# A change to a kernel

A Trainium2 kernel in raw Bass. Each change is traced through the code before it is run; then its result is given, and at the end why.

## The inputs

From the reference program:

~~~python
D_MODEL = 1024
BATCH = 1
SEQ = 512
DEPTH = 1
N_META = 16
GRID_W = 64
NA_WIN_ROWS = 8
NA_WIN_COLS = 16
NA_HEADS = 8
NA_HEAD_DIM = 64
NA_WIDTH = NA_HEADS * NA_HEAD_DIM
GLA_HEADS = 4
GLA_DK = 64
GLA_DV = 128
GLA_KW = GLA_HEADS * GLA_DK
GLA_VW = GLA_HEADS * GLA_DV
GLA_GATE_RANK = 16
GLA_GATE_TAU = 16.0
GLA_CHUNK = 64
MIX_WIDTH = NA_WIDTH + GLA_VW
IN_COLS = 3 * NA_WIDTH + 2 * GLA_KW + 2 * GLA_VW + 2 * GLA_GATE_RANK
D_FF = 2816
CONV_W = 3
RMS_EPS = 1e-6
N_HEADS = 8
HEAD_DIM = 64
ATTN_WIDTH = N_HEADS * HEAD_DIM
IDX_HEADS = 8
IDX_DIM = 64
TOPK_MAX = 256
Q_BLOCK = 128
CONV_CH = 512
CONV_WIDTH = 31
D_FF_2 = -(-8 * D_MODEL // (3 * 256)) * 256
N_MOD = 6
EPS = 1e-6
_drawn_inputs = setup_inputs
def setup_inputs(seed=0):
    out = dict(first_inputs(seed))
    for name, value in second_inputs(seed + 1).items():
        if name != "x":
            out[name + "_2"] = value
    return out
def setup_inputs(seed=0):
    import zlib
    import numpy as np
    out = dict(_drawn_inputs(seed))
    spreads = {}
    factors = {'ffn_conv_b': 3.201,
     'norm_mix_g_2': 8.0,
     'b_dw_2': 23.913,
     'conv_ln_g_2': 37.753,
     'conv_ln_b_2': 39.032,
     'norm_ffn_g_2': 8.0,
     'b_ada_2': 4.335,
     'norm_final_g_2': 7.697}
    for name, (base, spread) in spreads.items():
        noise = np.random.default_rng([zlib.crc32(name.encode()), seed]).standard_normal(out[name].shape)
        drawn = base * np.exp(spread * noise) if base else spread * noise
        out[name] = __import__('jax').numpy.asarray(drawn.astype(out[name].dtype))
    for name, factor in factors.items():
        out[name] = (out[name] * factor).astype(out[name].dtype)
    return out
~~~

## The kernel

This version passes the check below. Parts that the changes do not touch are left out, as marked.

~~~python
import numpy as np
import concourse.bass as bass
from concourse import mybir
from contextlib import ExitStack
F32 = mybir.dt.float32
F32R = mybir.dt.float32r
I32 = mybir.dt.int32
ALU = mybir.AluOpType
ACT = mybir.ActivationFunctionType
AX = mybir.AxisListType
P = 128
D = 1024
KD = D // P
# ... lines 14 to 18 left out
NA_H, DH = 8, 64
GLA_H, DK, DV, CHUNK = 4, 64, 128, 64
# ... lines 21 to 29 left out
FT = T - FT0
# ... lines 31 to 35 left out
ADA_EARLY = 40
VECS = [("mix_pre", 8), ("na_gain", 4), ("gate_bias", 4), ("gla_gain", 1), ("mix_post", 8),
        ("ffn_pre", 8), ("cw", 44 * CONVF), ("cb", 44), ("ffn_post", 8),
        ("mix2", 8), ("w_dw", 4 * CONV_W), ("b_dw", 4), ("ln_g", 4), ("ln_b", 4), ("ffn2", 8),
        ("b_ada", 48), ("final", 8), ("c", 8), ("eps", 1)]
# ... lines 41 to 46 left out
UNITS = [("z", 1), ("q_gl", 2), ("k_gl", 2), ("v_gl", 4), ("mixed", 16), ("w_o", 8), ("ffn_in", 2 * JF), ("ffn_out", 24),
# ... lines 48 to 55 left out
T0 = {}
_at = 0
for _n, _w in UNITS:
    T0[_n] = _at
    _at += {"ffn_out": 8, "ffn_out2": 0, "proj2": 16, "out2": 0}.get(_n, _w)
# ... lines 61 to 67 left out
def na_places(a):
    c0, W = na_window(a)
    body, meta = (META, 0) if a < 2 else (0, 8 * W)
    bias = (0, 272, 288, 688)[a]
    return c0, W, body, meta, bias
# ... lines 73 to 89 left out
def ada_by(j):
    return min(ADA_EARLY, ADA_RING + 5 * j // 3)
# ... lines 92 to 95 left out
def build(nc, wstream, ada, hT, vecs, consts, masks, scanm, bias, up, out):
    ctx = ExitStack()
    with ctx:
# ... lines 99 to 117 left out
        ones = sb("ones", [P, P], at); at += 512
# ... lines 119 to 122 left out
        def v(name, k=0, n=1):
            return vec[:, VCOL[name] + k:VCOL[name] + k + n]
# ... lines 125 to 175 left out
        S = sb("S", [P, 2, NCHUNK, 2, DV], arena(GATES))
# ... lines 177 to 223 left out
        rb = sb("rb", [P, 512], arena(117888))
        rbc = sb("rbc", [P, 8, 64], arena(45568))
        S2 = sb("S2", [P, 4, SEQ], arena(76928))
        pt2 = [sb("pt2a", [P, 2, SEQ], arena(85120)), sb("pt2b", [P, 2, SEQ], arena(16896))]
        sq4 = sb("sq4", [P, 2, T], arena(76928))
        ub4 = sb("ub4", [P, 2, T], arena(81152))
        rstd4 = sb("rstd4", [P, T], arena(85376))
        dtab = sb("dtab", [P, 896], arena(89216))
        caus = sb("caus", [P, P], arena(92800))
        ah = sb("ah", [P, 4, SEQ], arena(93312), F32R)
        al = sb("al", [P, 4, SEQ], arena(101504), F32R)
        v2T = sb("v2T", [P, 4, SEQ], arena(93312))
        wi2T = sb("wi2T", [72, SEQ], arena(101504))
        lnt = sb("lnt", [P, 4, SEQ], arena(109696))
        lnr = sb("lnr", [P, SEQ], arena(117888))
        res = sb("res", [P, KD, SEQ], U_AT)
        G = ctx.enter_context(nc.psum_tensor("G", [P, 2, 2, 512], F32))
        B4 = ctx.enter_context(nc.psum_tensor("B4", [P, 4, 512], F32))
        def norm_halves(W):
            return (1, W) if W <= 512 else (2, W // 2)
        ROWS4 = [(0, META + SEQ // 2), (META + SEQ // 2, SEQ // 2)]
        NORMS = {"mix_pre": (0, T), "mix_post": (1, FT), "ffn_pre": (2, FT), "ffn_post": (3, SEQ),
                 "mix2": (4, SEQ), "ffn2": (5, SEQ), "final": (6, SEQ)}
        ADDED = ("mix_pre", "mix_post", "ffn_post", "ffn2", "final")
        HALVED = ("mix_post", "ffn_post", "ffn2", "final")
        HW = SEQ // 2
        HALF_SQUARED = {"mix_post": 2, "ffn_post": 6, "ffn2": 11, "final": 14}
        MIX2_ROOT = 9
        EARLY = 3
        STEPS = [(k, 0, HW) for k in range(EARLY)] + [(k, HW, HW) for k in range(EARLY)] + [(k, 0, SEQ) for k in range(EARLY, KD)]
        SPLITS = {"mix_pre": 0, "mix": 8, "ffn_pre": 16, "mix2": 24, "ffn2": 24 + len(STEPS)}
        GLA_FIRST = (4, 5, 6, 7, 0, 1, 2, 3)
        def added_before(norm):
            i = ADDED.index(norm)
            return (KD - 2) * i + (1 if i else 0)
        def normed_bank(i):
            return G[:, (1 - (T0["out2"] + KD - 1) + i) % 2, 1, :]
        def unadded(norm):
            return sum(1 for n, (r, _w) in NORMS.items() if n not in ADDED and r < NORMS[norm][0])
# ... lines 263 to 268 stand in the diff
        @block.sync
        def _(sp):
            sp.dma_start(vec[:, 0:KD], vecs[:, 0:KD]).then_inc(s["pre_in"], 16)
            def load_h(k):
                sp.dma_start(h[:, k, :], hT[:, k, :]).then_inc(s[f"h_in{k % 4}"], 16)
            def load_unit(n):
                if n >= RING:
                    sp.wait_ge(s["unit_used"], n - RING + 1)
                sp.dma_start(raw[:, n % RING, :], wstream[n, :, :]).then_inc(s[f"unit_in{n % RING}"], 16)
            load_unit(0)
            load_h(0)
            load_unit(1)
            load_h(1)
            load_h(2)
            for k in range(3, KD):
                sp.wait_ge(s[f"h_in{(k - 3) % 4}"], 16 * ((k - 3) // 4) + 16)
                load_h(k)
            sp.dma_start(vec[:, KD:NVEC], vecs[:, KD:NVEC]).then_inc(s["vec_in"], 16)
            sp.dma_start(ones[:, :], consts[:, P:2 * P]).then_inc(s["ones_in"], 16)
            sp.wait_ge(s["h_in1"], 32)
            load_unit(2)
            sp.dma_start(upt[:, :], up).then_inc(s["up_in"], 16)
            sp.dma_start(scan_keep[:, :, :], scanm).then_inc(s["gla_in"], 16)
            load_unit(3)
            sp.wait_ge(s["unit_in2"], 16)
            sp.dma_start(ident[:, :], consts[:, 0:P]).then_inc(s["ident_in"], 16)
            sp.dma_start(gmask[:, :, :], masks).then_inc(s["gmask_in"], 16)
            for hp in range(2):
                sp.dma_start(biasn[:, hp, :, :], bias[:, hp, :, :]).then_inc(s[f"bias_in{hp}"], 16)
            def load_ada(x):
                i = x % ADA_RING
                if x >= ADA_RING:
                    sp.wait_ge(s["ada_used"], x - ADA_RING + 1)
                elif x == 4:
                    sp.wait_ge(s["ylow_done"], JF)
                sp.dma_start(ada_in[i][:, :], ada[x, :, :]).then_inc(s[f"ada_in{i}"], 16)
            def load_late(k):
                if k >= 2:
                    sp.wait_ge(s["ada_used"], ADA_EARLY + k - 1)
                sp.dma_start(ada_late[k % 2][:, :], ada[ADA_EARLY + k, :, :]).then_inc(s[f"ada_late{k % 2}"], 16)
            for n in range(RING, NUNIT):
                load_unit(n)
                j = n - U0["ffn_out"] - RING + 1
                if j == 0:
                    for x in range(ADA_RING):
                        load_ada(x)
                elif j >= 1:
                    for x in range(ada_by(j - 1), ada_by(j)):
                        load_ada(x)
                j = n - U0["ffn_in2"] - RING
                if j >= 0 and j % 4 == 0 and j < 4 * KD:
                    load_late(j // 4)
            for half in range(2):
                for k in range(0, KD, 2):
                    sp.wait_ge(s["res_done"], KD * half + k + 2)
                    sp.dma_start(out[:, k:k + 2, HW * half:HW * half + HW], res[:, k:k + 2, HW * half:HW * half + HW])\
                        .then_inc(s["stored"], 16)
            sp.wait_ge(s["stored"], 16 * KD)
        @block.gpsimd
        def _(pool):
            pool.memset(warm[:, :], 1.0).then_inc(s["warm_in"], 1)
            pool.wait_ge(s["unit_split"], 2)
            for n in range(2, NUNIT):
                i = n % RING
                pool.wait_ge(s["unit_hi"], n + 1)
                pool.tensor_tensor(wlo[:, i, :], raw[:, i, :], whi[:, i, :].bitcast(F32), ALU.subtract)\
                    .then_inc(s["unit_split"], 1)
        @block.tensor
        def _(pe):
            def keep_running(n, w=ones, u=vec):
                for _i in range(n):
                    pe.matmul(B4[:, 3, 256:512], w[:, 0:P], u[:, 0:256], start=True, stop=True)
            def sum_first():
                pe.wait_ge(s["act_step"], 2)
                pe.wait_ge(s["gate_low"], 1)
                for x in range(2):
                    for part in range(2):
                        last = pe.matmul(B4[:, x, 0:T // 2], ones_r[:, :], sum1[:, part, x * (T // 2):(x + 1) * (T // 2)],
                                         start=(part == 0), stop=(part == 1))
                last.then_inc(s["ss_ps"], 1)
            def sum_half(norm, half):
                r, W = NORMS[norm]
                sq, _ub, acc = scratch(norm)
# ... lines 352 to 363 stand in the diff
                nh, hw = norm_halves(W)
                pe.wait_ge(s["sq_done"], KD * r + k + 1)
                for x in range(nh):
                    last = pe.matmul(B4[:, x, 0:hw], ones[:, :], scratch(norm)[0][:, k % 2, x * hw:(x + 1) * hw],
                                     start=(k == 0), stop=(k == KD - 1))
                last.then_inc(s["sq_used"], 1)
            def split_ready(group, k):
                pe.wait_ge(s["ulo_done"], SPLITS[group] + k + 1)
            def unit_ready(n):
                pe.wait_ge(s["unit_split"], n + 1)
            def residual_free(name, c):
                if c >= 2:
                    pe.wait_ge(s["h_done"], KD * (2 if name == "out2" else 3) + c - 1)
                else:
                    tile_free(T0[name] + c)
            def tile_free(t, at_least=2):
                pe.wait_ge(s["evac_done"], t - 1)
            def product(dst, slot, blocks, hi, lo, off, W, first=True, last=True, ready=None, halves=None):
                nh, hw = norm_halves(W)
                halves = halves or [(x * hw, hw) for x in range(nh)]
                for i, (b, k) in enumerate(blocks):
                    if ready:
                        ready(b)
                    for j, (w, u) in enumerate(((whi, hi), (whi, lo), (wlo, hi))):
                        for x, (x0, xw) in enumerate(halves):
                            ins = pe.matmul(dst[:, x, 0:xw], w[:, slot, b * P:(b + 1) * P],
                                            u[:, k, off + x0:off + x0 + xw],
                                            start=(first and i == 0 and j == 0),
                                            stop=(last and i == len(blocks) - 1 and j == 2))
                return ins
            def fm_tile(n, t, off=0, W=T, halves=None, order=range(KD)):
                unit_ready(n)
                if t >= 2:
                    tile_free(t)
                hi, lo = (xhi, xlo) if W == SEQ else (uhi, ulo)
                product(G[:, t % 2], n % RING, [(k, k) for k in order], hi, lo, off, W, halves=halves)\
                    .then_inc(s["unit_used"], 1)
            def two_tiles(n, t, ready, hi=uhi, lo=ulo, off=0, W=T, halves=None, order=range(KD)):
                for i, k in enumerate(order):
# ... lines 403 to 429 left out
            def half_tile(dst, n, half):
                unit_ready(n)
                ins = product(dst, n % RING, [(k, k) for k in range(4 * half, 4 * half + 4)], uhi, ulo, 0, T,
# ... lines 433 to 556 left out
            for hh in range(GLA_H):
# ... lines 558 to 560 left out
                for x in range(2):
                    bank = G[:, 1, x, 0:T // 2] if hh == 2 else B4[:, 2 * (hh % 3 % 2) + x, 0:T // 2]
                    last = pe.matmul(bank, ones[:, :], gsq[:, hh, x * (T // 2):(x + 1) * (T // 2)],
# ... lines 564 to 682 left out
                    meta_turn()
            W2 = U0["w_o"]
            def mixed_blocks(x, blocks, first, last):
                for i, k in enumerate(blocks):
                    split_ready("mix", k - 4 if k >= 4 else k + 4)
                    ins = product(G[:, 1 - x], (W2 + x) % RING, [(k, k)], uhi, ulo, FT0, FT,
                                  first=(first and i == 0), last=(last and i == len(blocks) - 1))
                return ins
            unit_ready(W2 + 1)
            pe.wait_ge(s["meta_kept"], 1)
            mixed_blocks(1, (4, 5, 6, 7), True, False)
            pe.wait_ge(s["na_s"], 16)
            pe.wait_ge(s["na_acc"], 3)
            for x in range(2):
                pe.matmul(B4[:, x, 0:T // 2], ones[:, :], accn[:, x * (T // 2):(x + 1) * (T // 2)], start=True, stop=False)
            pe.wait_ge(s["na_sq"], 4)
            pe.matmul(B4[:, 0, META:T // 2], ones[:, :], sqn[:, 1, META:T // 2], start=False, stop=True)
            pe.matmul(B4[:, 1, 0:T // 2], ones[:, :], sqn[:, 1, T // 2:T], start=False, stop=True).then_inc(s["na_ss"], 1)
            unit_ready(W2)
            pe.wait_ge(s["na_div"], 4)
            mixed_blocks(0, (4, 5, 6, 7), True, False)
            for k in range(4):
                for x in range(2):
                    last = mixed_blocks(x, (k,), False, k == 3)
                    if k == 3:
                        last.then_inc(s["unit_used"], 1)
            for i in range(2, 7):
                fm_tile(U0["w_o"] + i, T0["w_o"] + i, FT0, FT, order=GLA_FIRST)
            n, t, hw = U0["w_o"] + 7, T0["w_o"] + 7, FT // 2
            unit_ready(n)
            tile_free(t)
            product(G[:, t % 2, 0:1], n % RING, [(k, k) for k in GLA_FIRST], uhi, ulo, FT0, hw).then_inc(s["tile_half"], 1)
            product(G[:, t % 2, 1:2], n % RING, [(k, k) for k in GLA_FIRST[:4]], uhi, ulo, FT0 + hw, hw, last=False)
            sum_half("mix_post", 0)
            product(G[:, t % 2, 1:2], n % RING, [(k, k) for k in GLA_FIRST[4:]], uhi, ulo, FT0 + hw, hw, first=False)\
                .then_inc(s["unit_used"], 1)
            sum_half("mix_post", 1)
            pe.wait_ge(s["vec_in"], 16)
            keep_running(9)
# ... lines 722 to 728 stand in the diff
                else:
                    two_tiles_by_steps(U0[name], T0[name], group)
                for i in range(2, 2 * JF):
                    fm_tile(U0[name] + i, T0[name] + i, 0, W)
            def ffn_out(name, before_tile):
                before = 0 if name == "ffn_out" else JF
                def part_ready(k):
                    pe.wait_ge(s["ylow_done"], before + k + 1)
                for c in range(KD - 1):
                    t = T0[name] + c
                    for x in range(3):
                        n = U0[name] + 3 * c + x
                        unit_ready(n)
                        if x == 0:
                            before_tile(t)
                        ks = range(BLK * x, min(BLK * (x + 1), JF))
                        product(G[:, t % 2], n % RING, [(k - BLK * x, k) for k in ks], yhi, ylo, 0, SEQ,
                                first=(x == 0), last=(x == 2), ready=(lambda i: part_ready(BLK * x + i)) if c == 0 else None).then_inc(s["unit_used"], 1)
                    if name == "ffn_out" and c in (3, 5):
                        mod_turned((c - 3) // 2, ada_acc[(c - 3) // 2], B4[:, 2:4, :])
                t, norm = T0[name] + KD - 1, "ffn_post" if name == "ffn_out" else "final"
                for half in range(2):
                    for x in range(3):
                        n = U0[name] + 3 * (KD - 1) + x
                        if half == 0:
                            unit_ready(n)
                            if x == 0:
                                before_tile(t)
                        blocks = [(k - BLK * x, k) for k in range(BLK * x, min(BLK * (x + 1), JF))]
                        if half == 1 and x == 0:
                            if name == "ffn_out2":
                                pe.wait_ge(s["mod_read"], 4)
                            product(G[:, t % 2, 1:2], n % RING, blocks[:4], yhi, ylo, HW, HW, last=False)
                            if name == "ffn_out":
                                pe.wait_ge(s["ada_used"], KD * 3)
                                pe.wait_ge(s["mod_read"], 2)
                                for k in range(4):
                                    mod_chunk(2, ada_acc[2], k)
                            sum_half(norm, 0)
# ... lines 768 to 776 left out
            def mod_turned(part, acc, banks):
                pe.wait_ge(s["ada_used"], KD * (part + 1))
                if part == 1:
                    pe.wait_ge(s["mod_read"], 1)
                for k in range(KD):
                    last = pe.transpose(banks[:, k // 4, (k % 4) * P:(k % 4 + 1) * P], acc[:, k * P:(k + 1) * P], ident[:, :])
                last.then_inc(s["mod_ps"], 1)
            def mod_part(part, acc):
                pe.wait_ge(s["ada_used"], KD * (part + 1))
                for k in range(KD):
                    mod_chunk(part, acc, k)
            def mod_chunk(part, acc, k):
                last = pe.matmul(B4[:, 3, KD * part + k:KD * part + k + 1],
                                 acc[:, k * P:(k + 1) * P], ones[:, 0:1], start=True, stop=True)
                if k == KD - 1:
                    last.then_inc(s["mod_ps"], 1)
            ffn_in("ffn_in", "ffn_pre", FT)
            ffn_out("ffn_out", tile_free)
            def mix2_sums(half):
                r = NORMS["mix2"][0]
                for k in range(KD):
# ... lines 798 to 801 left out
                    last = pe.matmul(B4[:, half, 0:HW], ones[:, :], sqh[:, half, k, :], start=(k == 0), stop=(k == KD - 1))
# ... lines 803 to 807 left out
            pe.wait_ge(s["ada_used"], KD * 4)
# ... lines 809 to 838 left out
            for e in range(24):
# ... lines 840 to 853 left out
                if e == 7:
                    pe.wait_ge(s["ln_added"], 3)
                    pe.matmul(G[:, 1, 1, :], ones[:, :], lnt[:, 0, :], start=True, stop=True).then_inc(s["ln_ps"], 1)
                if e == 15:
                    pe.wait_ge(s["wi2_done"], 1)
                    pe.wait_ge(s["ln_added"], 6)
                    pe.matmul(G[:, 0, 1, :], ones[:, :], lnt[:, 0, :], start=True, stop=True).then_inc(s["ln_ps"], 1)
# ... lines 861 to 966 left out
            ffn_out("ffn_out2", lambda t: residual_free("ffn_out2", t - T0["ffn_out2"]))
        @block.scalar
        def _(act):
            rounded = [0]
            def hi_through(n):
                while rounded[0] <= min(n, NUNIT - 1):
                    m = rounded[0]
                    act.wait_ge(s[f"unit_in{m % RING}"], 16 * (m // RING) + 16)
                    act.activation(whi[:, m % RING, :], raw[:, m % RING, :], ACT.Copy).then_inc(s["unit_hi"], 1)
                    rounded[0] += 1
            def ln_and_exp():
                nc.scalar.preload_act_table_set("natural_log_exp_and_others")
            def square(norm, k, src):
                r, W = NORMS[norm]
                depth = square_depth(norm)
                if k >= depth:
                    if norm in ADDED:
                        act.wait_ge(s["sq_added"], added_before(norm) + k + 1 - depth)
                    else:
                        act.wait_ge(s["sq_used"], KD * unadded(norm) + k - 1)
                act.activation(scratch(norm)[0][:, k % depth, 0:W], src, ACT.Square).then_inc(s["sq_done"], 1)
            def root(norm):
                r, W = NORMS[norm]
                nh, hw = norm_halves(W)
                rstd = scratch(norm)[2]
                if norm in ADDED:
                    act.wait_ge(s["ss_ps"], ADDED.index(norm) + 1)
                else:
                    act.wait_ge(s["sq_used"], KD * (unadded(norm) + 1))
                act.activation(rstd[:, 0:W].rearrange("p (x w) -> p x w", x=nh), B4[:, 0:nh, 0:hw], ACT.Ln,
                               bias=v("eps"), scale=1.0 / D).then_inc(s["ln_done"], 1)
                act.wait_ge(s["ln_done"], r + 1)
                act.activation(rstd[:, 0:W], rstd[:, 0:W], ACT.Exp, scale=-0.5).then_inc(s["rstd_done"], 1)
            def square_half(norm, half, src):
                depth = square_depth(norm)
                if half == 0:
                    act.wait_ge(s["sq_added"], added_before(norm) + KD - depth)
                hw = NORMS[norm][1] // 2
                act.activation(scratch(norm)[0][:, (KD - 1) % depth, hw * half:hw * half + hw], src, ACT.Square)\
                    .then_inc(s["half_step" if half == 0 else "sq_done"], 1)
            def root_half(norm, half, dst=None):
                r, W = NORMS[norm]
# ... lines 1009 to 1015 stand in the diff
                else:
                    act.wait_ge(s["ln_done"], r + 1)
                    if norm == "ffn2":
                        act.wait_ge(s["u_done"], len(STEPS) + EARLY)
                act.activation(rstd if dst is None else dst, rstd, ACT.Exp, scale=-0.5)\
                    .then_inc(s["half_step" if half == 0 else "rstd_done"], 1)
            def high_step(norm, i):
                k, c0, w = STEPS[i]
                shift = mod[:, k:k + 1] if norm == "mix2" else mod[:, 24 + k:25 + k]
                act.wait_ge(s["u_done"], len(STEPS) * {"mix2": 0, "ffn2": 1}[norm] + i + 1)
                act.activation(xhi[:, k, c0:c0 + w], normed_bank(i)[:, 0:w], ACT.Identity, bias=shift)\
                    .then_inc(s["uhi_done"], 1)
            def mix2_root(half):
                rstd = rstd4[:, HW * half:HW * half + HW]
                act.wait_ge(s["sq_used"], KD + half + 1)
                act.activation(rstd, B4[:, half, 0:HW], ACT.Ln, bias=v("eps"), scale=1.0 / D)\
                    .then_inc(s["half_step" if half == 0 else "ln_done"], 1)
                if half == 0:
                    act.wait_ge(s["half_step"], MIX2_ROOT)
                else:
                    act.wait_ge(s["ln_done"], NORMS["mix2"][0] + 1)
                    act.wait_ge(s["u_done"], EARLY)
                act.activation(B4[:, 2, HW * half:HW * half + HW], rstd, ACT.Exp, scale=-0.5)\
                    .then_inc(s["half_step" if half == 0 else "rstd_done"], 1)
            def tile_ready(n):
                act.wait_ge(s["unit_used"], n + 1)
            def evac(name, i, dst, func=ACT.Copy, rows=P, W=T, ahead=RING - 1, **kw):
                n, t = U0[name] + i, T0[name] + i
                nh, hw = norm_halves(W)
                tile_ready(n)
                act.activation(dst.rearrange("p (x w) -> p x w", x=nh), G[0:rows, t % 2, 0:nh, 0:hw], func, **kw)\
                    .then_inc(s["evac_done"], 1)
                hi_through(n + ahead)
            ln_and_exp()
            act.wait_ge(s["pre_in"], 16)
            hi_through(0)
            for k in range(KD):
                act.wait_ge(s[f"h_in{k % 4}"], 16 * (k // 4) + 16)
                act.activation(uhi[:, k, :], h[:, k, :], ACT.Copy, scale=v("mix_pre", k)).then_inc(s["uhi_done"], 1)
# ... lines 1055 to 1059 left out
            act.activation(ones_r[:, :], ones[:, :], ACT.Copy).then_inc(s["act_step"], 1)
# ... lines 1061 to 1069 left out
            def gate_log(j):
# ... lines 1071 to 1076 left out
                act.activation(te[:, b, :], te[:, b, :], ACT.Exp, scale=-1.0).then_inc(s["act_step"], 1)
                act.wait_ge(s["act_step"], 4 + 2 * j + 2)
                act.activation(te[:, b, :], te[:, b, :], ACT.Ln, bias=1.0).then_inc(s["gate_ln"], 1)
            def gate_exp(j):
                act.wait_ge(s["gate_b"], 2 * j + 1)
                act.activation(qdec[:, j, :], kend[:, j, :], ACT.Exp, scale=1.0 / 16).then_inc(s["gate_eb"], 1)
                act.activation(kinv[:, j, :], kend[:, j, :], ACT.Exp, scale=-1.0 / 16).then_inc(s["gate_eb"], 1)
                ends = (META - 1, META + CHUNK - 1) if j < 2 else (0, META)
                act.activation(dec[:, j, 0:1], kend[:, j, ends[0]:ends[0] + 1], ACT.Exp, scale=1.0 / 16)
                act.activation(dec[:, j, 1:NCHUNK], kend[:, j, ends[1]:ends[1] + CHUNK * (NCHUNK - 2) + 1:CHUNK], ACT.Exp,
                               scale=1.0 / 16)
                act.wait_ge(s["gate_b"], 2 * j + 2)
                act.activation(tx[:, j, :], tx[:, j, :], ACT.Exp, scale=1.0 / 16).then_inc(s["gate_ed"], 1)
# ... lines 1090 to 1140 left out
            for hh in range(GLA_H):
                act.wait_ge(s["gss_ps"], hh + 1)
                bank = G[:, 1, :, 0:T // 2] if hh == 2 else B4[:, 2 * (hh % 3 % 2):2 * (hh % 3 % 2) + 2, 0:T // 2]
                act.activation(grs[:, hh, :].rearrange("p (x w) -> p x w", x=2), bank, ACT.Ln,
                               bias=v("eps"), scale=1.0 / DV).then_inc(s["gln_done"], 1)
# ... lines 1146 to 1149 left out
            def na_exp(st):
# ... lines 1151 to 1155 left out
                for par in range(2):
                    act.activation(sc[:, st % 3, par, 0:8 * W + META], sc[:, st % 3, par, 0:8 * W + META], ACT.Exp,
                                   bias=nmx[:, 2 * (st % 3) + par:2 * (st % 3) + par + 1],
# ... lines 1159 to 1177 left out
            for st in range(18):
# ... lines 1179 to 1187 left out
                if st == 0:
                    act.activation(grs[:, :, :], grs[:, :, :], ACT.Exp, scale=-0.5).then_inc(s["grs_done"], 1)
                if st in (3, 7):
                    act.wait_ge(s["na_s"], st + 1)
                    hp = st // 4 + 2
                    act.dma_start(biasn[:, hp % 2, :, :], bias[:, hp, :, :]).then_inc(s[f"bias_in{hp % 2}"], 16)
# ... lines 1194 to 1220 left out
            act.activation(rstdn[:, :].rearrange("p (x w) -> p x w", x=2), B4[:, 0:2, 0:T // 2], ACT.Ln,
                           bias=v("eps"), scale=1.0 / 512).then_inc(s["na_ln"], 1)
            act.wait_ge(s["na_ln"], 1)
            act.activation(rstdn[:, :], rstdn[:, :], ACT.Exp, scale=-0.5).then_inc(s["na_rstd"], 1)
# ... lines 1225 to 1235 left out
            for half in range(2):
                cols = slice(FT // 2 * half, FT // 2 * (half + 1))
# ... lines 1238 to 1242 left out
                act.activation(m1[:, 7, cols], G[:, t % 2, half, 0:FT // 2], ACT.Copy)\
# ... lines 1244 to 1246 left out
            for k in range(KD):
                act.wait_ge(s["h_done"], k + 1)
                square("ffn_pre", k, h[:, k, FT0:T])
                act.activation(uhi[:, k, 0:FT], h[:, k, FT0:T], ACT.Copy, scale=v("ffn_pre", k)).then_inc(s["uhi_done"], 1)
            root("ffn_pre")
# ... lines 1252 to 1265 left out
            for c in range(KD - 1):
                t = T0["ffn_out"] + c
                hi_through(U0["ffn_out"] + 3 * c + RING)
                act.wait_ge(s["unit_used"], U0["ffn_out"] + 3 * c + 3)
                act.activation(m2[:, c, :], G[:, t % 2, 0, :], ACT.Copy).then_inc(s["evac_done"], 1)
                act.wait_ge(s["evac_done"], t + 1)
                hi_through(U0["ffn_out"] + 3 * c + RING + 1)
                square("ffn_post", c, m2[:, c, :])
            t = T0["ffn_out"] + KD - 1
# ... lines 1275 to 1282 left out
            for half in range(2):
                cols = slice(HW * half, HW * half + HW)
                if half == 0:
                    act.wait_ge(s["tile_half"], HALVED.index("ffn_post") + 1)
                else:
                    act.wait_ge(s["unit_used"], U0["ffn_out"] + 3 * KD)
                square_half("ffn_post", half, G[:, t % 2, half, 0:HW])
                act.activation(m2[:, KD - 1, cols], G[:, t % 2, half, 0:HW], ACT.Copy)\
# ... lines 1291 to 1296 left out
                root_half("ffn_post", half, (B4[:, 2, 0:HW], G[:, t % 2, 0, 0:HW])[half])
                if half == 0:
                    act.wait_ge(s["ada_used"], ADA_EARLY)
# ... lines 1300 to 1333 left out
            for i in range(4):
                evac("q2", i, q2[:, i, :], W=SEQ)
                if i == 1:
                    act.wait_ge(s["wi2_ps"], 1)
                    act.activation(wi2[:, :, :], G[:, 0, 1, 0:32].rearrange("p (a n) -> p a n", a=4), ACT.Copy,
                                   scale=8 ** -0.5).then_inc(s["wi2_done"], 1)
            for i in range(2):
                evac("k2", i, k2[:, i, :], W=SEQ)
            for e in range(24):
                b = 1 + e // 8
                act.wait_ge(s["idx_ps"], e + 1)
                act.activation(B4[:, e % 4, 0:P * (b + 1)], B4[:, e % 4, 0:P * (b + 1)], ACT.Relu, scale=64 ** -0.5)\
# ... lines 1346 to 1356 left out
                if e == 17:
                    act.wait_ge(s["ln_ps"], 2)
                    act.activation(lnr[:, :], G[:, 0, 1, :], ACT.Ln, bias=v("eps"), scale=1.0 / CONV_CH)\
                       .then_inc(s["lnv_read"], 1)
                    act.wait_ge(s["lnv_read"], 1)
                    act.activation(lnr[:, :], lnr[:, :], ACT.Exp, scale=-0.5).then_inc(s["lnr_done"], 1)
                if e == 21:
                    for j in range(4):
                        act.wait_ge(s["lnx_done"], j + 1)
                        act.activation(lnt[:, j, :], cacc[:, j, :], ACT.Silu, bias=v("ln_b", j)).then_inc(s["silu_done"], 1)
# ... lines 1367 to 1371 left out
            def exp2(r):
# ... lines 1373 to 1376 left out
                for par in range(2):
                    i = 2 * (r % 2) + par
                    act.activation(S2[:, i, 0:P * (b + 1)], S2[:, i, 0:P * (b + 1)], ACT.Exp, bias=nmx[:, i:i + 1],
# ... lines 1380 to 1465 left out
        def _(dve):
# ... lines 1467 to 1496 left out
            def add_square(norm, k):
                r, W = NORMS[norm]
                sq, _ub, acc = scratch(norm)
                depth = square_depth(norm)
                before = added_before(norm)
                dve.wait_ge(s["sq_done"], KD * r + k + 1)
                if k >= 2:
                    dve.wait_ge(s["sq_added"], before + k - 1)
                dve.tensor_tensor(acc[:, 0:W], sq[:, 0, 0:W] if k == 1 else acc[:, 0:W], sq[:, k % depth, 0:W], ALU.add)\
                   .then_inc(s["sq_added"], 1)
# ... lines 1507 to 1518 left out
            for k in range(1, KD):
                first_low(k)
                add_square("mix_pre", k)
# ... lines 1522 to 1526 left out
            def normed(dst, bank, rows=P):
                dve.tensor_tensor(dst.rearrange("p (x w) -> p x w", x=2), bank[0:rows, :, 0:T // 2],
                                  rstd1[0:rows, :].rearrange("p (x w) -> p x w", x=2), ALU.mult).then_inc(s["evac_done"], 1)
            def normed_qkv(name, i, dst, bank):
                dve.wait_ge(s["unit_used"], U0[name] + i + 1)
                normed(dst[:, i, :], bank)
# ... lines 1533 to 1595 left out
            def evac_columns(i, dst):
                both = G[:, 0].rearrange("p x w -> p (x w)")[:, META:META + 992].rearrange("p (x w) -> p x w", x=2)
                dve.tensor_tensor(dst[:, 0:META], G[:, 0, 0, 0:META], rstd1[:, 0:META], ALU.mult)
                if MIXED[i][0] == "k":
                    dve.tensor_tensor(dst[:, T:T + META], G[:, 0, 0, 0:META], rstd1[:, 0:META], ALU.mult)
                dve.tensor_tensor(dst[:, META:T].rearrange("p (c x r) -> p x r c", x=2, r=4),
# ... lines 1602 to 1756 left out
            for k in range(1, KD - 1):
                add_square("mix_post", k)
            dve.wait_ge(s["half_step"], HALF_SQUARED["mix_post"] + 2)
            dve.wait_ge(s["rstd_done"], 2)
            for k in range(KD + 2):
# ... lines 1762 to 1770 left out
                if k >= 2:
                    q = k - 2
                    dve.wait_ge(s["uhi_done"], SPLITS["ffn_pre"] + q + 1)
                    dve.scalar_tensor_tensor(ulo[:, q, 0:FT], h[:, q, FT0:T], v("ffn_pre", q), uhi[:, q, 0:FT].bitcast(F32),
                                             ALU.mult, ALU.subtract).then_inc(s["ulo_done"], 1)
            dve.wait_ge(s["ulo_done"], SPLITS["ffn_pre"] + KD)
# ... lines 1777 to 1786 left out
            def conv3(p, half):
                x = p % 3
                src, dst = (av, ag)[half], B4[:, 2 * half + p % 2, :]
# ... lines 1790 to 1794 left out
                dve.tensor_scalar(dst, taps[0], w(0), v("cb", half + 2 * p), ALU.mult, ALU.add).then_inc(s["conv_step"], 1)
                dve.wait_ge(s["conv_step"], 4 * p + (2 * half + 1))
                dve.scalar_tensor_tensor(dst, taps[1], w(1), dst, ALU.mult, ALU.add)\
                   .then_inc(s["conv_step"], 1)
                dve.wait_ge(s["conv_step"], 4 * p + (2 * half + 2))
                dve.scalar_tensor_tensor(dst, taps[2], w(2), dst, ALU.mult, ALU.add)\
                   .then_inc(s["conv_done"], 1)
            def gated(p, before):
                x = p % 3
                y, value = (B4[:, p % 2, :], B4[:, p % 2, :]) if before == 0 else (yf[:, x, :], tv[:, x, :])
                dve.tensor_tensor(y, value, tg[:, x, :], ALU.mult).then_inc(s["yf_done"], 1)
                dve.wait_ge(s["yhi_done"], p + (before + 1))
                dve.tensor_tensor(ylo[:, p, :], y, yhi[:, p, :].bitcast(F32), ALU.subtract)\
                   .then_inc(s["ylow_done"], 1)
            for p in range(JF):
                take(p, 0)
                conv3(p, 0)
                take(p, 1)
                conv3(p, 1)
                dve.wait_ge(s["gelu_done"], p + 1)
                gated(p, 0)
            dve.wait_ge(s["ylow_done"], JF)
            dve.wait_ge(s["csilu"], 1)
            def ada_step(x, block, acc):
                k = x % KD
                part = B4[:, 0:2, :].rearrange("p a b -> p (a b)") if x < ADA_EARLY else acc[:, :]
                if x:
                    dve.wait_ge(s["ada_used"], x)
                if k == 0:
                    ins = dve.tensor_scalar(part, block[:, :], csilu[:, k:k + 1], None, ALU.mult)
                else:
                    ins = dve.scalar_tensor_tensor(part if k < KD - 1 else acc[:, :], block[:, :], csilu[:, k:k + 1], part,
                                                   ALU.mult, ALU.add)
                ins.then_inc(s["ada_used"], 1)
            def mod_sums(part, banks):
                dve.wait_ge(s["mod_ps"], part + 1)
                for x in range(2):
                    last = dve.tensor_reduce(mod[:, KD * part + 4 * x:KD * part + 4 * x + 4],
                                             banks[:, x, :].rearrange("p (k m) -> p k m", k=4), AX.X, ALU.add)
                last.then_inc(s["mod_read"], 1)
            x = 0
# ... lines 1836 to 1847 stand in the diff
            dve.scalar_tensor_tensor(gm2, mod[:, 8:16], 1.0, v("mix2", 0, 8), ALU.add, ALU.mult).then_inc(s["modv_done"], 1)
            dve.wait_ge(s["modv_done"], 1)
            t = T0["ffn_out"] + KD - 1
            for half in range(2):
                cols, hcols = slice(HW * half, HW * half + HW), slice(META + HW * half, META + HW * half + HW)
                if half == 0:
                    dve.wait_ge(s["half_step"], HALF_SQUARED["ffn_post"] + 2)
                    factor, added = B4[:, 2, 0:HW], s["h_half"]
                else:
                    dve.wait_ge(s["rstd_done"], NORMS["ffn_post"][0] + 1)
                    dve.wait_ge(s["h_half"], KD)
                    factor, added = G[:, t % 2, 0, 0:HW], s["h_done"]
                for k in range(KD + 1):
                    if k < KD:
                        if k >= 2:
                            dve.wait_ge(added, KD * half + k - 1)
                        dve.scalar_tensor_tensor(G[:, 1 - t % 2, k % 2, 0:HW], m2[:, k, cols], v("ffn_post", k), factor,
                                                 ALU.mult, ALU.mult).then_inc(s["normed"], 1)
                    if k >= 1:
                        q = k - 1
                        dve.wait_ge(s["normed"], KD * (half + 1) + q + 1)
                        dve.tensor_tensor(h[:, q, hcols], h[:, q, hcols], G[:, 1 - t % 2, q % 2, 0:HW], ALU.add)\
                           .then_inc(added, 1)
            normalise("mix2", 0)
            link(dve.memset(z2[:, :, 0:CONV_W - 1], 0.0))
            def gated_u(j):
                dve.wait_ge(s["evac_done"], T0["u2"] + 2 * j + 2)
                x = z2[:, j, CONV_W - 1:CONV_W - 1 + SEQ]
                dve.tensor_tensor(x, x, sgm[:, j % 2, :], ALU.mult).then_inc(s["z_done"], 1)
                dve.wait_ge(s["z_done"], j + 1)
            order = conv_order()
            taps = [op for op in order if op[1] < CONV_W - 1]
            for j, k in order:
                z, w = z2[:, j, k:k + SEQ], v("w_dw", 4 * k + j)
                if (j, k) == (2, 0):
                    mod_sums(4, G[:, :, 1, :])
                    dve.tensor_tensor(mod[:, 16:32], B4[:, 3, 16:32], v("b_ada", 16, 16), ALU.add)
                    dve.wait_ge(s["mod_read"], 3)
                    link(dve.tensor_tensor(mod[:, 32:40], mod[:, 32:40], v("b_ada", 32, 8), ALU.add))
# ... lines 1887 to 2005 left out
            def finish(half):
                cols = slice(HW * half, HW * half + HW)
# ... lines 2008 to 2012 left out
                for k in range(KD):
                    dve.scalar_tensor_tensor(res[:, k, cols], h[:, k, META + HW * half:META + HW * half + HW], v("final", k),
                                             rstd2[:, cols], ALU.mult, ALU.mult).then_inc(s["res_done"], 1)
            def add_residual(name, per, scale, norm):
                before = KD * (2 if name == "out2" else 3)
                for c in range(KD - 1):
                    dve.wait_ge(s["unit_used"], U0[name] + per * (c + 1))
                    dve.scalar_tensor_tensor(h[:, c, META:T], G[:, (T0[name] + c) % 2, 0, :], scale(c), h[:, c, META:T],
                                             ALU.mult, ALU.add).then_inc(s["h_done"], 1)
                    if c >= 2:
                        add_square(norm, c - 1)
                add_square(norm, KD - 2)
                c, t = KD - 1, T0[name] + KD - 1
                for half in range(2):
                    cols = slice(META + HW * half, META + HW * half + HW)
# ... lines 2028 to 2033 left out
                    dve.scalar_tensor_tensor(h[:, c, cols], G[:, t % 2, half, 0:HW], scale(c), h[:, c, cols],
# ... lines 2035 to 2042 left out
            for p in range(JF):
                dve.wait_ge(s["evac_done"], T0["ffn_in2"] + 2 * p + 2)
                gated(p, JF)
                if 4 <= p <= 18 and p % 2 == 0:
                    k = p // 2 - 2
                    dve.wait_ge(s[f"ada_late{k % 2}"], 16 * (k // 2) + 16)
                    ada_step(ADA_EARLY + k, ada_late[k % 2], ada_sum)
# ... lines 2050 to 2055 left out
def _columns(w, cols):
    cols = list(cols)
    units = []
    for i in range(0, len(cols), P):
        c = cols[i:i + P]
# ... lines 2061 to 2073 left out
def layout(x):
# ... lines 2075 to 2082 left out
    stream += _columns(f["w_o"][0], range(D))
# ... lines 2084 to 2093 left out
    stream += _columns(f["w_out_2"][0], range(D))
# ... lines 2095 to 2099 left out
    vecs = {"mix_pre": f["norm_mix_pre"], "na_gain": f["na_out_gain"],
            "gate_bias": np.concatenate([f["gla_gate_bias_fwd"], f["gla_gate_bias_bwd"]], 1),
            "gla_gain": f["gla_out_gain"], "mix_post": f["norm_mix_post"], "ffn_pre": f["norm_ffn_pre"],
            "cw": f["ffn_conv_w"], "cb": f["ffn_conv_b"], "ffn_post": f["norm_ffn_post"],
            "mix2": f["norm_mix_g_2"], "w_dw": f["w_dw_2"], "b_dw": f["b_dw_2"], "ln_g": f["conv_ln_g_2"],
            "ln_b": f["conv_ln_b_2"], "ffn2": f["norm_ffn_g_2"], "b_ada": f["b_ada_2"],
            "final": f["norm_final_g_2"], "c": f["c_2"], "eps": np.full((1, P), EPS, np.float32)}
# ... lines 2107 to 2112 left out
    onesm = np.ones((P, P), np.float32)
# ... lines 2114 to 2118 left out
    keep = np.ones((P, 2, T), np.float32)
# ... lines 2120 to 2123 left out
    bias = np.zeros((P, NA_H, 48, 8), np.float32)
    for q in range(P):
        bias[q] = rpb[:, 7 - q % 8:15 - q % 8, 15 - q // 8:63 - q // 8].transpose(0, 2, 1)
    tables = np.zeros((P, NA_H, 960), np.float32)
    for a in (0, 1, 3):
# ... lines 2129 to 2133 left out
        tables[:, :, at + body:at + body + 8 * W] = \
            np.where(seen[:, None, :, None], bias[:, :, w0:w0 + W], np.float32(-1e30)).reshape(P, NA_H, 8 * W)
    bias = tables.reshape(P, 4, 2, 960)
# ... lines 2137 to 2140 left out
    ada = np.ascontiguousarray(f["w_ada_2"][0].reshape(KD, P, NMOD, D).transpose(2, 0, 1, 3).reshape(-1, P, D))
    return {"wstream": stream, "ada": ada, "hT": h, "vecs": vecs, "consts": consts, "masks": masks,
            "scanm": keep, "bias": bias, "up": up}
def kernel(**inputs):
# ... lines 2145 to 2153 left out
    return np.ascontiguousarray(np.asarray(result).transpose(2, 1, 0).reshape(1, SEQ, D))
~~~

## The check

Each version is built for the chip and then run in the instruction-level simulator with its race detector on. The run must end, and the outputs must be finite and agree with the reference within bounds. A version can fail by a data race, a semaphore race, a deadlock, NaN or inf, wrong values, a read of memory that it has not written, or a refusal by the build. The simulator fills memory that was never written with NaN and refuses most reads of bytes that still belong to an earlier tile.

## Change 1, to the kernel above

~~~diff
--- before.py
+++ after.py
@@ -263,6 +263,10 @@
         def scratch(norm):
             return {"mix_pre": (sq1, None, rstd1), "ffn_post": (sq3, ub3, rstd3),
                     "mix2": (sq4, ub4, rstd4), "ffn_pre": (sq2, None, rstdf)}.get(norm, (sq2, ub2, rstd2))
+        def half_sum(norm, half):
+            if norm == "ffn_post" and half == 0:
+                return G[:, 1 - (T0["ffn_out"] + KD - 1) % 2, 1, :]
+            return B4[:, half, :]
         def square_depth(norm):
             return 3 if norm == "mix_pre" else 2
         block = ctx.enter_context(nc.Block())
@@ -352,12 +356,15 @@
                 hw = W // 2
                 cols = slice(hw * half, hw * half + hw)
                 pe.wait_ge(s["sq_added"], added_before(norm) + KD - 2)
-                pe.matmul(B4[:, half, 0:hw], ones[:, :], acc[:, cols], start=True, stop=False)
+                if norm == "ffn_post" and half == 1:
+                    pe.wait_ge(s["ada_used"], ADA_EARLY)
+                dst = half_sum(norm, half)
+                pe.matmul(dst[:, 0:hw], ones[:, :], acc[:, cols], start=True, stop=False)
                 if half == 0:
                     pe.wait_ge(s["half_step"], HALF_SQUARED[norm] - (1 if norm in ("mix_post", "ffn_post") else 0))
                 else:
                     pe.wait_ge(s["sq_done"], KD * (r + 1))
-                pe.matmul(B4[:, half, 0:hw], ones[:, :], sq[:, (KD - 1) % square_depth(norm), cols], start=False, stop=True)\
+                pe.matmul(dst[:, 0:hw], ones[:, :], sq[:, (KD - 1) % square_depth(norm), cols], start=False, stop=True)\
                     .then_inc(s["ss_ps"], 1)
             def sum_step(norm, k):
                 r, W = NORMS[norm]
@@ -722,7 +729,8 @@
             def ffn_in(name, group, W):
                 def block_ready(k):
                     if name == "ffn_in":
-                        sum_step("ffn_pre", k)
+                        for j in ((0,), (1,), (2,), (3,), (4, 5), (6,), (7,), ())[k]:
+                            sum_step("ffn_pre", j)
                     split_ready(group, k)
                 if name == "ffn_in":
                     two_tiles(U0[name], T0[name], block_ready, W=W)
@@ -1009,7 +1017,7 @@
                 hw = W // 2
                 rstd = scratch(norm)[2][:, hw * half:hw * half + hw]
                 act.wait_ge(s["ss_ps"], 2 * HALVED.index(norm) + half + 2)
-                act.activation(rstd, B4[:, half, 0:hw], ACT.Ln, bias=v("eps"), scale=1.0 / D)\
+                act.activation(rstd, half_sum(norm, half)[:, 0:hw], ACT.Ln, bias=v("eps"), scale=1.0 / D)\
                     .then_inc(s["half_step" if half == 0 else "ln_done"], 1)
                 if half == 0:
                     act.wait_ge(s["half_step"], HALF_SQUARED[norm] + 1)
@@ -1836,12 +1844,14 @@
             for k in range(1, KD):
                 if k in (4, 6):
                     mod_sums(k // 2 - 2, B4[:, 2:4, :])
+                if k == KD - 2:
+                    add_square("ffn_post", k)
                 while x < ada_by(3 * k + 5):
                     part = x // KD
                     dve.wait_ge(s[f"ada_in{x % ADA_RING}"], 16 * (x // ADA_RING) + 16)
                     ada_step(x, ada_in[x % ADA_RING], ada_acc[part])
                     x += 1
-                if k < KD - 1:
+                if k < KD - 2:
                     add_square("ffn_post", k)
             dve.wait_ge(s["mod_read"], 2)
             link(dve.tensor_tensor(mod[:, 0:16], mod[:, 0:16], v("b_ada", 0, 16), ALU.add))
~~~

### Trace

1. The hunks in order.
- Hunk 1 adds `half_sum`: for `ffn_post` half 0 it names the bank `G[:, 1 - t % 2, 1, :]`, and otherwise `B4[:, half, :]`.
- Hunk 2 makes `sum_half` write `half_sum`, and adds a PE wait `ada_used >= ADA_EARLY` for `ffn_post` half 1.
- Hunk 3 regroups the `sum_step("ffn_pre", j)` calls in `block_ready`: j=5 moves to k=4, 6 to k=5, 7 to k=6, none at k=7.
- Hunk 4 makes the Ln in `root_half` read `half_sum`.
- Hunk 5 moves DVE's `add_square("ffn_post", 6)` ahead of the ada steps of k=6.

2. Which bank is it? JF is 22 (44 columns of `cb`). The UNITS widths give T0["ffn_in"] = 1+2+2+4+16+8 = 33 and T0["ffn_out"] = 77, so t = 84 and t % 2 = 0. The new bank is `G[:, 1, 1, :]`, a full 2 KiB bank, [P, 512] after indexing. Only columns 0:256 are used. PE writes it and ScalarE reads it, both legal for PSUM.

3. Who used `G[:, 1, 1]` before? The `ffn_out` tiles have W=SEQ, so one half each: tile 83 lies in `G[:, 1, 0]`. Tile 84 lies in `G[:, 0, 0:1]` and `G[:, 0, 1:2]`. The last `ffn_in` tile of odd index is 75. `tile_free(77)` waits `evac_done >= 76`, so on PE that tile is evacuated long before `sum_half`. The group still open at that moment is half 1 of tile 84, in `G[:, 0, 1]`. The Trainium skill's PSUM page says `first_mm` clears bits of the written bank only, so that partial sum keeps its bits.

4. Who uses `G[:, 1, 1]` next? DVE writes `G[:, 1 - t % 2, k % 2, 0:HW]`, hitting this bank at k=1. Before that it waits `half_step >= HALF_SQUARED["ffn_post"] + 2` = 8. With the constant 6 covering the half 0 square, the `m2[:, 7]` copy and their predecessors, `root_half` gives 7 on Ln and 8 on Exp. Exp itself waits for 7. So Ln has finished reading before DVE writes.

5. The `ss_ps` count: `sum_first` 1, `mix_post` 2 and 3, `ffn_post` 4 and 5. `root_half` waits 2*1+0+2 = 4 and then 5. The matmul and Ln name the same function result, so writer and reader agree on the bank.

6. Why was B4 bank 0 guarded before? `ada_step` for x < 40 accumulates in `B4[:, 0:2, :]`. In the old order at k=6, the loop `while x < ada_by(23)` ran first. `ada_by(23)` = min(40, ADA_RING + 38) = 40, so `sq_added` 19 implied all ada steps. That implication is gone now: could PE overwrite a live accumulator? Half 0 goes to G instead. Half 1 writes `B4[:, 1, 0:256]` only after `ada_used >= 40`, and each step increments `ada_used` once on completion, so all 40 have read and written by then. The later `mix2_sums` writes to `B4[:, 0]` follow that wait on the same PE queue.

7. Does ACT still depend on the lost implication? Half 0's Exp writes `B4[:, 2, 0:HW]`, which `mod_sums(1, B4[:, 2:4, :])` reads at the top of k=6. PE waits `mod_read >= 2` before `mod_chunk` and `sum_half(norm, 0)`; ACT then waits `ss_ps`. That chain orders it. The ada steps hold banks 0 and 1, `mod_chunk` holds bank 3, Exp holds bank 2, Ln reads G: no shared bank. ACT's printed `act.wait_ge(s["ada_used"], ADA_EARLY)` between halves remains. Now `square_half` and the `m2[:, 7]` copy may overlap the last ada steps. They write `sq3` slot 1 and `m2`, which ACT already writes during earlier ada steps; the SBUF addresses and lines 1291 to 1296 are left out.

8. `add_square` counts. The new loop does k=1..5 at the bottom and k=6 at the top of trip 6; trip 7 does none. `added_before("ffn_post")` = 6*2+1 = 13, so additions reach 18 after k=5 and 19 after k=6. PE waits 13+6 = 19. For k=6 DVE waits `sq_done >= 24+7` = 31 and `sq_added >= 18`. ACT's square 6 waits `sq_added >= 18`; `square_half` waits 19. All are met.

9. Could the earlier wait for `sq_done` 31 starve ada loads and stall SP? Before trip 6, DVE has done `ada_by(20)` = min(40, R+33) steps, R being ADA_RING. The line `elif x == 4` under x < R implies R >= 5, so at least 38 are done. SP's most demanding load, x=39, needs `ada_used >= 40 - R`, at most 35. SP therefore cannot be stuck on ada, and it feeds the units of tile 83.

10. Can the new PE wait for 40 hang? With R=5, x=39 is loaded at j=21, behind `unit_used >= U0 + 21`, which is tile 83's last unit. A larger R needs no larger j. DVE's remaining ada steps wait only for those loads and for their own count. Tile 84's increments are not needed. No cycle.

11. `rstd3` use: `add_square(6)` finishes the accumulation before PE reads either half. Half 0's Ln overwrites columns 0:256 after PE's half 0 read; half 1 reads 256:512. Disjoint.

12. Hunk 3, steps by hand. k=0 takes j=0; k=4 takes 4 then 5; k=5 takes 6; k=6 takes 7. Each of 0..7 occurs once and in order, so `start` at 0 and `stop` at 7 hold, and `sq_used` still reaches 8 for `root`. Does step 5 at k=4 wait on something behind it? It waits `sq_done >= 22`. ACT's square 5 needs `sq_used >= 4`, met by steps 0..3, and `h_done >= 6`. Square 6 needs 5 (step 4), square 7 needs 6 (step 5), each issued earlier.

13. The DVE side: `h_done` 6 comes before or beside `ulo` 4, whose wait is `uhi_done` of q=4; ACT supplies it after square 4, needing `sq_used` 3. PE's block product at k=4 is not in this chain in the printed lines; lines 1762 to 1770 and 403 to 429 are left out. The `sq2` slots alternate 4→0, 5→1, and `square` keeps reuse guarded by `sq_used`.

14. Weighing. No step leaves a fault. The riskiest new access is PE's half 1 sum in `B4[:, 1]` beside the ada accumulator, closed by `pe.wait_ge(s["ada_used"], ADA_EARLY)`. Next is the G bank, closed by the `half_step` wait of 8. What remains is in omitted lines: SBUF overlaps and other users of `G[:, 1, 1]`. The forecast is a pass.

Verdict before the run: it passes the check (chance of passing: 86 in 100).

### Result

The version passed the check. It also gave the right result on a Trainium2 chip.

## Why change 1 passed

A near version failed with a data race:

~~~text
PsumBankConflict: PSUM bank conflict (core 0): PE WRITE(B4) and the earlier DVE WRITE(B4) both use PSUM bank 4, partitions 0-31, and nothing orders them: the earlier instruction is DVE instruction #539 and engine PE is only synchronized with DVE instructions through #538.
[cut]
~~~

From that version to this one:

~~~diff
--- before.py
+++ after.py
@@ -264,4 +264,8 @@
             return {"mix_pre": (sq1, None, rstd1), "ffn_post": (sq3, ub3, rstd3),
                     "mix2": (sq4, ub4, rstd4), "ffn_pre": (sq2, None, rstdf)}.get(norm, (sq2, ub2, rstd2))
+        def half_sum(norm, half):
+            if norm == "ffn_post" and half == 0:
+                return G[:, 1 - (T0["ffn_out"] + KD - 1) % 2, 1, :]
+            return B4[:, half, :]
         def square_depth(norm):
             return 3 if norm == "mix_pre" else 2
@@ -353,10 +357,13 @@
                 cols = slice(hw * half, hw * half + hw)
                 pe.wait_ge(s["sq_added"], added_before(norm) + KD - 2)
-                pe.matmul(B4[:, half, 0:hw], ones[:, :], acc[:, cols], start=True, stop=False)
+                if norm == "ffn_post" and half == 1:
+                    pe.wait_ge(s["ada_used"], ADA_EARLY)
+                dst = half_sum(norm, half)
+                pe.matmul(dst[:, 0:hw], ones[:, :], acc[:, cols], start=True, stop=False)
                 if half == 0:
                     pe.wait_ge(s["half_step"], HALF_SQUARED[norm] - (1 if norm in ("mix_post", "ffn_post") else 0))
                 else:
                     pe.wait_ge(s["sq_done"], KD * (r + 1))
-                pe.matmul(B4[:, half, 0:hw], ones[:, :], sq[:, (KD - 1) % square_depth(norm), cols], start=False, stop=True)\
+                pe.matmul(dst[:, 0:hw], ones[:, :], sq[:, (KD - 1) % square_depth(norm), cols], start=False, stop=True)\
                     .then_inc(s["ss_ps"], 1)
             def sum_step(norm, k):
@@ -1011,5 +1018,5 @@
                 rstd = scratch(norm)[2][:, hw * half:hw * half + hw]
                 act.wait_ge(s["ss_ps"], 2 * HALVED.index(norm) + half + 2)
-                act.activation(rstd, B4[:, half, 0:hw], ACT.Ln, bias=v("eps"), scale=1.0 / D)\
+                act.activation(rstd, half_sum(norm, half)[:, 0:hw], ACT.Ln, bias=v("eps"), scale=1.0 / D)\
                     .then_inc(s["half_step" if half == 0 else "ln_done"], 1)
                 if half == 0:
~~~

The place most likely to break is the move of `add_square("ffn_post", 6)` ahead of trip 6's ada steps. `sum_half` waits for `sq_added` 13 + 6 = 19. In the old order that count came after every ada step; now it can arrive while `ada_step` is still accumulating in `B4[:, 0:2, :]`.

Two lines keep it right. `half_sum` sends half 0 to `G[:, 1, 1, :]`, and `pe.wait_ge(s["ada_used"], ADA_EARLY)` holds half 1 until all 40 steps have finished. Ln reads the same `half_sum` bank, and DVE's later writes to that G bank wait for `half_step` 8, one past Ln's 7.

The near version had the move but not these lines, so its half 0 sum wrote `B4[:, 0, 0:256]` with no wait on DVE work later than the count of 19. `G` fills four banks, so the message's PSUM bank 4 is likely `B4[:, 0]`. DVE #538 is then likely the moved `add_square` and #539 the first ada step behind it; the message does not name them.

The deciding rule is in the message, two engines in one bank with nothing ordering them, and the Trainium skill's PSUM page also forbids it.

The trace in hindsight. The forecast was right. Step 6 decided it: it saw that `sq_added` 19 no longer implies finished ada steps, and closed both halves with the G bank and the `ada_used` wait. The near version's message confirms that this hazard was real.



Step 7 left the SBUF addresses of `sq3` and `m2` open, step 13 rested partly on the left-out normalising lines, and step 14 left other users of `G[:, 1, 1]` open. The simulator pass settles these for the checker, and the chip run gave the right result. Steps 9 and 10 took ADA_RING to be at least 5 from the `x == 4` branch, as the constant is not printed; no hang occurred.

To carry over. When an increment is moved ahead of other work on its engine, list what its waiters relied on it to prove finished, and check that each PSUM bank that work still uses is either avoided or guarded by its own wait.
